# A change to a kernel

A Trainium2 kernel in raw Bass. Each change is traced through the code before it is run; then its result is given, and at the end why.

## The inputs

From the reference program:

~~~python
D_MODEL = 1024
BATCH = 1
SEQ = 512
DEPTH = 1
N_MIXERS = 2
N_META = 16
FOX_HEADS = 16
FOX_HEAD_DIM = D_MODEL // FOX_HEADS
FOX_Q_BLOCK = 128
HGRN_EXPAND = 128
HGRN_HEADS = D_MODEL // HGRN_EXPAND
HGRN_DK = HGRN_EXPAND
HGRN_DV = D_MODEL // HGRN_HEADS
HGRN_CHUNK = 64
FFN_HIDDEN = -(-8 * D_MODEL // (3 * 256)) * 256
N_FOX = (DEPTH + N_MIXERS - 1) // N_MIXERS
N_HGRN = DEPTH // N_MIXERS
EPS = 1e-6
CHUNK = 64
D_CONV = D_MODEL
CONV_K = 31
SSM_EXPAND = 2
D_INNER = SSM_EXPAND * D_MODEL
SSM_HEADDIM = 64
SSM_HEADS = D_INNER // SSM_HEADDIM
SSM_GROUPS = 4
SSM_HPG = SSM_HEADS // SSM_GROUPS
SSM_STATE = 128
SSM_CONV_K = 4
N_BRANCHES = 2
IN_GLU = 2 * D_CONV
IN_Z = D_INNER
IN_XBC = D_INNER + 2 * SSM_GROUPS * SSM_STATE
IN_DT = SSM_HEADS
IN_GATE = N_BRANCHES * D_MODEL
D_IN_PROJ = IN_GLU + IN_Z + IN_XBC + IN_DT + IN_GATE
MOE_GROUPS = 8
MOE_EXPERTS_PER_GROUP = 8
N_EXPERTS = MOE_GROUPS * MOE_EXPERTS_PER_GROUP
MOE_TOP_K = 2
D_FF_EXPERT = D_MODEL // 2
def setup_inputs(seed=0):
    out = dict(first_inputs(seed))
    for name, value in second_inputs(seed + 1).items():
        if name != "x":
            out[name + "_2"] = value
    return out
def setup_inputs(seed=0):
    import zlib
    import numpy as np
    out = dict(_drawn_inputs(seed))
    spreads = {}
    factors = {'attn_norm': 6.557,
     'ffn_norm': 3.544,
     'fox_q_norm': 8.0,
     'fox_k_norm': 8.0,
     'b_ada_2': 2.958,
     'norm1_g_2': 7.913,
     'cv_dw_b_2': 8.0,
     'cv_ln_g_2': 8.0,
     'cv_ln_b_2': 8.0,
     'ssm_conv_b_2': 8.0,
     'd_skip_2': 168.803,
     'ssm_norm_g_2': 8.0,
     'norm2_g_2': 6.317,
     'b_grp_2': 8.0,
     'b_er_2': 8.0,
     'final_g_2': 23.86}
    for name, (base, spread) in spreads.items():
        noise = np.random.default_rng([zlib.crc32(name.encode()), seed]).standard_normal(out[name].shape)
        drawn = base * np.exp(spread * noise) if base else spread * noise
        out[name] = jnp.asarray(drawn.astype(out[name].dtype))
    for name, factor in factors.items():
        out[name] = (out[name] * factor).astype(out[name].dtype)
    return out
~~~

## The kernel

This version passes the check below. Parts that the changes do not touch are left out, as marked.

~~~python
from collections import namedtuple
from contextlib import ExitStack
import numpy as np
import concourse.bass as bass
from concourse import mybir
F32 = mybir.dt.float32
U32 = mybir.dt.uint32
I32 = mybir.dt.int32
F32R = mybir.dt.float32r
ALU = mybir.AluOpType
ACT = mybir.ActivationFunctionType
AX = mybir.AxisListType.X
T = 512
NM = 16
L = T + NM
# ... lines 16 to 23 left out
CONST_COLS = [("ident", 128), ("ones", 128), ("bones", 128), ("ustrict", 128), ("cmask", 128), ("smask", 128),
# ... lines 25 to 41 left out
DMA_SEMS = ["const", "in0", "in1", "in2", "in3", "param", "ol", "c_d", "nck0", "nck1", "w0", "w1", "w2", "w3", "m0", "m1", "m2", "m3", "m4",
            "spill", "sgs0", "sgs1", "yspill", "ysp0", "ysp1", "y01", "ymix", "sgb", "x2b", "rw", "n2d0", "n2d1", "scat",
            "xg0", "xg1", "yo0", "yo1", "g2", "g2b", "acs_d", "ab0", "ab1", "ab2", "out"]
SEMS = ["sq", "sq_used", "dg", "lo_p", "lo_d", "hn", "hnm", "hn_hi", "sc", "gr_hi", "gr_lo", "gr_used",
        "nsq", "nrm", "lp_d", "lp_a", "cscan", "nckm", "qk", "sdone", "pmax", "pexp", "prec", "pnorm", "pv", "o_hi", "o_lo",
# ... lines 47 to 55 left out
class Banks:
    def __init__(self, ps, full, free):
        self.ps, self.full, self.free = ps, full, free
        self.turn, self.count, self.uses = 0, [0] * 8, {}
    def take(self, *key, bank=None, skip=()):
        if bank is None:
            while self.turn % 8 in skip:
                self.turn += 1
            bank = self.turn % 8
            self.turn += 1
# ... lines 66 to 73 left out
    def wait_ge(self, sem, value):
        if self.seen.get(id(sem), 0) < value:
            self.seen[id(sem)] = value
            self.engine.wait_ge(sem, value)
class Count:
    def __init__(self, sem):
        self.sem, self.n = sem, 0
    def next(self):
        self.n += 1
        return self.sem
# ... lines 84 to 109 left out
def bank_table(ps):
# ... lines 111 to 131 left out
    for c in range(2):
# ... lines 133 to 136 left out
        for kk in range(4):
            norm("v", 4 * c + kk, held)
# ... lines 139 to 146 left out
    ps.before = list(ps.count)
# ... lines 148 to 153 left out
    ps.turn = 0
# ... lines 155 to 423 left out
def build_program(nc, a):
    with ExitStack() as ctx:
        sem = {n: ctx.enter_context(nc.semaphore(n)) for n in DMA_SEMS + SEMS}
# ... lines 427 to 435 left out
        A = ctx.enter_context(nc.sbuf_tensor("arena", [128, 32768], F32))
# ... lines 437 to 440 left out
        CBM = ctx.enter_context(nc.sbuf_tensor("cbm", [128, 512], F32))
        ST = ctx.enter_context(nc.sbuf_tensor("stat", [128, 16], F32))
        PS = ctx.enter_context(nc.psum_tensor("ps", [128, 8, 512], F32))
        RR = parts["ring_r"]
        PSF = PS[:, :, :].rearrange("p a b -> p (a b)")
        ps = Banks(PS, full, free)
        bank_table(ps)
        def C(name, r0=0, r1=128):
            at, n = CO[name]
            return CS[r0:r1, at:at + n]
        def P(name, r0=0, r1=128):
            at, n = PO[name]
            return PR[r0:r1, at:at + n]
        def pc(name, k):
            at, _ = PO[name]
            return PR[:, at + k:at + k + 1]
        def view(off, *dims):
            v = A[:, off:off + int(np.prod(dims))]
            if len(dims) == 2:
                v = v.rearrange("p (a b) -> p a b", a=dims[0])
            return v
        def parts_at(off, n):
            return parts[f"r{off}"][:, :].rearrange("p (a b) -> p a b", a=n)
        def cols(x, a_):
            return x.rearrange("p (a b) -> p a b", a=a_)
        ident, ones, bones = C("ident"), C("ones"), C("bones")
        wf = cols(P("wf"), 8)
        loads, grans, GH, GL, ada_load, ssd_load = weight_table(a, RG, RR, wf, cols(P("wdt"), 8), sem)
        gran_done = granule_uses(ps, sem["gr_used"])
        assert len(gran_done) == len(grans)
        last_gran = {ld: t for t, (ld, _) in enumerate(grans)}
        TMP = [SCR[:, 0:528], SCR[:, 528:1056]]
        RST = SCR[:, 1056:1584]
        ACC = [RST, CBM[:, 0:512]]
        MEAN = CBM[:, :]
        SC = SCR[:, 1584:1592]
        MOD = SCR[:, 1592:1640]
        ADAP = view(30080, 1, 512)[:, 0, :]
        hT = view(0, 8, L)
        hnH, hnL = parts_at(4224, 8), parts_at(25984, 8)
        hnm = cols(CBM[:, 0:256], 8)
        kT, v = view(8448, 8, L), view(13696, 4, D)
# ... lines 483 to 489 stand in the diff
        PB = [[SCR[:, 0:528], SCR[:, 528:1056]], [SCR[:, 1056:1584], A[:, 4224:4752]], [A[:, 4752:5280], A[:, 5280:5808]]]
        PT = [view(12672, 2, 512), view(5808, 2, 512)]
        PTM = [view(6832 + 256 * i, 2, 128)[0:NM] for i in range(2)]
        NMX, SUM = CBM[:, 256:320], CBM[:, 320:384]
        fH, fL = parts_at(4224, 8), parts_at(28672, 8)
        RB = A[:, 8320:8832]
        hidH, hidL = parts_at(12416, 12), parts_at(18560, 12)
        AD, ADS = [A[:, 26752 + 512 * i:27264 + 512 * i] for i in range(2)], A[:, 27776:28288]
        HTM = [A[:, 24704 + 512 * i:25216 + 512 * i] for i in range(4)]
        TF = HTM[2:4]
        x2 = view(28672, 8, T)
        n1H, n1L = parts_at(0, 8), parts_at(4096, 8)
        UW = T + 30
        u_rows, cv = view(8192, 8, UW), view(12528, 8, T)
        cvH, cvL = parts_at(8192, 8), parts_at(12528, 8)
        ymix = view(28672, 8, T)
        Bf, Cf, Bt = view(18432, 4, T), view(20480, 4, T), view(22528, 4, 512)
        RAW = [A[:, at:at + 515] for at in (24576, 25092, 16640)] + [SCR[:, 0:515]]
        DT = view(25632, 4, T)[0:32]
        dtT, acsT = DT[:, 0, :], DT[:, 2, :]
        ALOG = P("alog", 0, 32)
        TK = view(27680, 5, 128)
        SGS = [A[:, 17408 + 512 * i:17920 + 512 * i] for i in range(2)]
        xsf, xdt, yT = view(8192, 4, T), view(10240, 4, 512), view(28672, 8, T)
        STS = [A[:, 13312 + 512 * i:13824 + 512 * i] for i in range(3)]
        XD = [A[:, 14848 + 512 * i:15360 + 512 * i] for i in range(2)]
        EB = [A[:, at:at + 512] for at in (15872, 16384, 25632)]
        ZB = [A[:, 16896:17408], A[:, 26144:26656]]
        MB = [view(12288, 2, 512), view(17408, 2, 512), view(26656, 2, 512)]
        CB2 = cols(CBM[:, :], 1).broadcast_to([128, 2, 512])
        ymix2, x2b, y01, SG = view(24576, 8, T), view(0, 8, T), view(8192, 8, T), view(20480, 8, T)
        yH, yL = [parts_at(12288, 8), parts_at(4096, 8)], [parts_at(8192, 8), parts_at(28672, 8)]
        mH, mL = parts_at(16384, 8), parts_at(24576, 8)
        RW = view(8192, 8, 72)
        RWG, RBC = view(9584, 8, 72), A[:, 10608:10680]
        SH2, SC2 = P("mod2r")[:, 0:8], P("mod2r")[:, 8:16]
        LG = view(8768, 4, 72)
        gmax, gidx, emax, eidx, eg, el8 = (view(9088 + o, 4, 8) for o in (0, 32, 64, 96, 128, 200))
        s1, s2, gp, tmp1, tmp2 = (view(9248 + 4 * i, 4, 1) for i in (0, 1, 2, 5, 6))
        msel, OHS, POS = view(9328, 4, 64), view(10096, 4, 64), view(10352, 4, 64)
        OH = [view(9584 + 256 * i, 4, 64) for i in range(2)]
        PRE = cols(SCR[:, 1056:1376], 5)
# ... lines 532 to 545 left out
        h2t = view(4096, 4, D)
        n2t = [A[:, 1024 * tt:1024 * tt + 1024] for tt in range(4)]
        XG = [A[:, 1024 * i:1024 * (i + 1)] for i in range(2)]
        XT = [view(2048 + 1024 * i, 8, 128) for i in range(2)]
        H13 = [A[:, 8192 + 512 * i:8192 + 512 * (i + 1)] for i in range(2)]
        YO = [A[:, 9216 + 512 * i:9216 + 512 * (i + 1)] for i in range(2)]
        HT = [view(10240 + 256 * i, 4, 64) for i in range(2)]
        SL = [view(10752 + 256 * i, 4, 64) for i in range(2)]
        EW = [A[:, 12288 + WC * i:12288 + WC * (i + 1)] for i in range(3)]
        OXG, OXT = XG[0][0:BLK, :], view(2048, 8, BLK)
# ... lines 556 to 565 left out
        def per_head(row, c, g):
            at = c * 32 + 8 * g
            return TK[:, row, at:at + 8].rearrange("p (h d) -> p h d", d=1).broadcast_to([128, 8, 64])
        def pick(n, h, m):
            return C("ident", 0, n)[:, h:h + 1].broadcast_to([n, m])
# ... lines 571 to 637 left out
        def pe(e):
# ... lines 639 to 675 left out
            def filler(out, n):
                for _ in range(n):
                    e.matmul(out, ones[:, 0:64], CS[:, 0:256], start=True, stop=True)
# ... lines 679 to 685 left out
            def sums_by_token(name, off=0):
# ... lines 687 to 693 left out
                for tt in range(4):
                    at = slice(off + 128 * tt, off + 128 * tt + 128)
                    for x in both[0]:
                        m = e.matmul(u.ap[:, tt:tt + 1], x[:, at], ones[:, 0:1], start=x is both[0][0], stop=x is both[0][1])
                    if many == 2:
                        out = u.ap[:, 4 + tt:5 + tt]
                        for x in both[0]:
                            e.matmul(out, x[:, at], C("eps"), start=x is both[0][0], stop=False)
                        for x in both[1]:
                            m = e.matmul(out, x[:, at], ones[:, 0:1], start=False, stop=x is both[1][1])
                m.then_inc(u.full, 1)
                if name == "x":
                    u = ps("xq")
                    w.wait_ge(u.free, u.n)
                    for x in both[0]:
                        m = e.matmul(u.ap[0:NM, 0:1], x[:, 0:NM], ones[:, 0:1], start=x is both[0][0], stop=x is both[0][1])
                    m.then_inc(u.full, 1)
            def spread(name, *key):
# ... lines 712 to 714 left out
                e.matmul(u.ap, ones, RST[:, :T], start=True, stop=True).then_inc(u.full, 1)
            def ada_columns(n):
# ... lines 717 to 719 left out
                for j in range(4):
                    m = e.matmul(u.ap[:, j:j + 1], ADS[:, j * 128:(j + 1) * 128], ones[:, 0:1], start=True, stop=True)
# ... lines 722 to 747 left out
            e.matmul(u.ap[:, 0:NM], ones[0:NM, :], RST[0:NM, T:L], start=True, stop=True).then_inc(u.full, 1)
            fill(2, "k", 0)
            pair([ps("k", 0), ps("k", 1)], XN)
            for c in range(2):
# ... lines 752 to 758 left out
                for j in range(4):
                    m = e.matmul(u.ap[:, 16 * j:16 * j + 16], ADAP[:, j * 128:(j + 1) * 128], C("sel16"), start=True, stop=True)
# ... lines 761 to 768 left out
            for c in range(2):
                ld = grans[9 + 4 * c][0]
                meta(ps("vm", c), ld, RG[:, (ld % 2) * WC:(ld % 2 + 1) * WC].rearrange("p (k n) -> p k n", k=8))
                for kk in range(4):
                    _, wh, wl = granule()
                    for tt in range(4):
                        u = ps("v", c, tt)
                        sl = slice(tt * 128, (tt + 1) * 128)
                        if kk == 0:
                            w.wait_ge(u.free, u.n)
                        for k in range(2):
                            kx = 2 * kk + k
# ... lines 781 to 783 left out
                        if kk == 3:
# ... lines 785 to 787 left out
                    head_norm("v", 4 * c + kk)
# ... lines 789 to 791 left out
                e.matmul(u.ap[0:16], C("sel16"), ADAP, start=True, stop=True).then_inc(u.full, 1)
# ... lines 793 to 885 left out
            def conv_sum(k):
# ... lines 887 to 890 left out
                m = e.matmul(u.ap, ones, cv[:, k, :], start=k == 0, stop=k == 7)
# ... lines 892 to 894 left out
            for q in range(4):
# ... lines 896 to 899 left out
                if q == 1:
# ... lines 901 to 903 left out
                    for c in range(4):
                        m = e.transpose(u.ap[:, c * 32:c * 32 + 32], dtT[:, c * 128:(c + 1) * 128], C("ident", 0, 32)[:, 0:32])
# ... lines 906 to 922 left out
            for c in range(4):
                m = e.transpose(u.ap[0:32, c * 128:(c + 1) * 128], TK[:, 0, c * 32:(c + 1) * 32], ident)
# ... lines 925 to 938 left out
            for c in range(4):
                m = e.transpose(u.ap[:, c * 32:c * 32 + 32], acsT[:, c * 128:(c + 1) * 128], C("ident", 0, 32)[:, 0:32])
# ... lines 941 to 945 left out
            e.matmul(u.ap[:, 0:128], ident[:, 127:128].broadcast_to([128, 128]), TK[:, 1, :], start=True, stop=True).then_inc(u.full, 1)
# ... lines 947 to 1060 left out
            for nt in range(8):
                whole("mo", nt, X=XM)
                if nt == 0:
# ... lines 1064 to 1066 left out
                    for k in range(8):
                        m = e.matmul(u.ap[:, 0:72], modcol(3, k).broadcast_to([128, 128]), RW[:, k, :], start=k == 0, stop=k == 7)
# ... lines 1069 to 1085 left out
            e.matmul(u.ap[:, 0:256], C("ustrict"), OHS.rearrange("p a b -> p (a b)"), start=True, stop=False)
            e.matmul(u.ap[:, 0:256], ones, PRE[:, 0:4, :].rearrange("p a b -> p (a b)"), start=False, stop=True)
            e.matmul(u.ap[:, 256:320], ones, PRE[:, 4, :], start=True, stop=True).then_inc(u.full, 1)
# ... lines 1089 to 1126 left out
            def turn(ex):
# ... lines 1128 to 1144 left out
            for n in range(NE + 2):
# ... lines 1146 to 1150 left out
                if 1 <= n <= NE:
                    turn(n - 1)
# ... lines 1153 to 1156 left out
            def block(at, done):
                loop_wait(e, osem["gather"], done * 16)
                for k in range(8):
                    m = e.transpose(PS[:, 0, k * BLK:(k + 1) * BLK], OXG[:, k * 128:(k + 1) * 128], C("ident", 0, BLK)[:, 0:BLK])
# ... lines 1161 to 1191 left out
        def act(e):
# ... lines 1193 to 1221 left out
            def root(u, name, nk, early=True):
                if name != "x":
                    w.wait_ge(sem["dg"], diags[name] - 1)
                if early:
                    e.activation(ST[:, 12:13], C("eps"), ACT.Sqrt)
                return evict(ST[:, 0:4], u, ACT.Sqrt, src=u.ap[:, 0:4], scale=1.0 / nk, bias=C("eps"))
            def head_norm(stage, j):
                done, new = norm_at(stage, j)
                if done is not None:
                    w.wait_ge(sem["nrm"], done)
                    for seg, (s0, n) in enumerate(SEGL if done < 8 else SEGT):
                        u = ps("nm", done, seg)
                        evict(RST[:, s0:s0 + n], u, ACT.Sqrt, src=u.ap[:, :n], scale=1.0 / 64, bias=C("eps"))
                if new is not None:
                    if new < 8:
                        x, n, u = kT[:, new, :], L, ps("k", new)
# ... lines 1238 to 1253 left out
            e.activation(ST[:, 12:13], C("eps"), ACT.Sqrt)
            for k in range(8):
                w.wait_ge(sem[f"in{k // 2}"], 16)
                square_row("x", k, hT[:, k, :], L)
            split_to(0)
            root(ps("x"), "x", D, early=False)
            u = ps("xq")
            evict(ST[0:NM, 4:5], u, ACT.Sqrt, src=u.ap[0:NM, 0:1], scale=1.0 / D, bias=C("eps", 0, NM))
            split_to(1)
            for k in range(8):
                w.wait_ge(sem["hn"], k + 1)
                e.activation(hnH[:, k, :], TMP[k % 2][:, NM:L], ACT.Copy).then_inc(sem["hn_hi"], 1)
            w.wait_ge(sem["param"], 16)
            e.activation(SC, P("c"), ACT.Silu).then_inc(sem["sc"], 1)
            w.wait_ge(sem["hn"], 8)
            for c in range(2):
                split_to(4 * c + 3)
                if c:
                    to_adap(ps("km", c), ps("ks", c))
                for nt in range(4 * c, 4 * c + 4):
                    next_tile()
                    evict(kT[:, nt, NM:L], ps("k", nt), ACT.Copy)
                    head_norm("k", nt)
                    if nt == 1:
                        to_adap(ps("km", 0), ps("ks", 0))
            next_tile()
            u = ps("f", 0)
            evict(FL[:, 0, NM:L], u, ACT.Identity, src=u.ap[0:16], bias=P("bf", 0, 16))
            u = ps("f", 1)
            evict(FL[:, 0, 0:NM], u, ACT.Identity, src=u.ap[0:16, :NM], bias=P("bf", 0, 16))
            w.wait_ge(sem["lp_d"], 1)
            e.activation(FL[:, 1, :], FL[:, 1, :], ACT.Exp).then_inc(sem["lp_a"], 1)
            for c in range(2):
                split_to(used[0] + 3)
                to_adap(ps("vm", c), ps("vs", c))
                for kk in range(4):
                    next_tile()
                    if kk == 3:
                        for tt in range(4):
                            evict(v[:, tt, c * 512:(c + 1) * 512], ps("v", c, tt), ACT.Copy)
                    head_norm("v", 4 * c + kk)
            for nt in range(8):
                next_tile()
                evict(qT[:, nt, :], ps("q", nt), ACT.Copy)
# ... lines 1298 to 1303 stand in the diff
            for m in range(32 + 3):
                if 2 <= m < 34:
                    u = ps("t", m - 2)
                    at = 128 * ((m - 2) % 4 + 1)
                    if m >= 4:
                        w.wait_ge(*pv_done(m - 4))
                    w.wait_ge(u.full, u.n + 1)
                    evict(PT[m % 2][:, :, 0:at], u, ACT.Copy, src=PS[:, 4:6, 0:at])
                    u = ps("tm", m - 2)
                    evict(PTM[m % 2], u, ACT.Copy, src=cols(u.ap[0:NM, 0:256], 2))
                if m < 32:
                    ln = NM + 128 * (m % 4 + 1)
                    for hh in range(2):
                        pb, n = PB[m % 3][hh][:, :ln], 2 * m + hh
                        w.wait_ge(sem["pmax"], n + 1)
                        e.activation(pb, pb, ACT.Exp, bias=NMX[:, n:n + 1], accum_out=SUM[:, n:n + 1]).then_inc(sem["pexp"], 1)
                if m >= 3 and (m - 3) % 4 == 3:
                    i = (m - 3) // 4
                    u = ps("o", i)
                    w.wait_ge(u.free, u.n + 1)
                    e.activation(oH[:, i, :], gT[:, i, :], ACT.Copy).then_inc(sem["o_hi"], 1)
            def square_after(u, name, k, src):
                w.wait_ge(u.free, u.n + 1)
                square_row(name, k, src, T)
            def high_fn(k):
                w.wait_ge(sem["hn"], 8 + k + 1)
                e.activation(fH[:, k, :], TF[k % 2], ACT.Copy).then_inc(sem["hn_hi"], 1)
            for nt in range(8):
                next_tile()
                if nt >= 2:
                    square_after(ps("op", nt - 2), "fn", nt - 2, hT[:, nt - 2, NM:L])
                if nt >= 1:
                    high_fn(nt - 1)
            square_after(ps("op", 6), "fn", 6, hT[:, 6, NM:L])
            high_fn(7)
            square_after(ps("op", 7), "fn", 7, hT[:, 7, NM:L])
            split_to(used[0] + 3)
            root(ps("fn"), "fn", D)
            evict(RB, ps("fnb"), ACT.Copy)
            def squares_fin(k):
                square_after(ps("fo", 1, k), "fin", k, hT[:, k, NM:L])
                square_row("fin", k, hT[:, k, NM:L], T, 1, pc("final_norm", k))
            for half, (k0, nk) in enumerate(HALVES):
# ... lines 1347 to 1363 left out
            e.activation(ST[:, 12:13], C("eps"), ACT.Sqrt)
# ... lines 1365 to 1367 left out
            e.activation(ST[:, 4:8], u.ap[:, 4:8], ACT.Sqrt, scale=1.0 / D, bias=C("eps2"))
            evict(ST[:, 8:12], u, ACT.Sqrt, src=u.ap[:, 0:4], scale=1.0 / D, bias=C("eps"))
# ... lines 1370 to 1384 left out
            for q in range(4):
# ... lines 1386 to 1393 left out
                if q == 3:
                    w.wait_ge(sem["lp_d"], 2)
                    e.activation(TK[:, 1, :], TK[:, 1, :], ACT.Exp).then_inc(sem["lp_a"], 1)
# ... lines 1397 to 1438 left out
            evict(TK[:, 1, :], u, ACT.Copy, src=u.ap[:, 0:128])
# ... lines 1440 to 1445 left out
            evict(TK[:, 2, :], u, ACT.Copy, src=u.ap[:, 0:128])
            next_tile()
            w.wait_ge(sem["tk_d"], 1)
            e.activation(TK[:, 3, :], TK[:, 3, :], ACT.Exp).then_inc(sem["tk2"], 1)
            e.activation(TK[:, 4, :], TK[:, 2, :], ACT.Exp).then_inc(sem["tk2"], 1)
# ... lines 1451 to 1462 left out
            def pair_a(g, i):
# ... lines 1464 to 1466 left out
                for hh in range(2):
                    for c in range(4):
                        sl, at = slice(c * 128, (c + 1) * 128), c * 32 + 2 * p + hh
                        e.activation(m[:, hh, sl], m[:, hh, sl], ACT.Relu, bias=TK[:, 1, at:at + 1], scale=-1.0).then_inc(sem["mrel"], 1)
# ... lines 1471 to 1575 left out
            e.activation(ST[:, 12:13], C("eps"), ACT.Sqrt)
# ... lines 1577 to 1602 left out
            for n in range(NE + 1):
                if n == 2:
                    for i in range(2):
                        w.wait_ge(sem[f"n2d{i}"], 32)
                        at = 2 * D + 512 * i
                        e.dma_start(G2[64 * i:64 * i + 64, :], a["g2_d"][:, at:at + 512].broadcast_to([64, 512])).then_inc(sem["g2b"], 16)
                    e.dma_start(FG, a["final_g"].broadcast_to([128, D])).then_inc(sem["param"], 16)
# ... lines 1610 to 1623 left out
            e.activation(SS, C("tok"), ACT.Sqrt).then_inc(sem["fc_a"], 1)
# ... lines 1625 to 1628 left out
            for tt in range(4):
# ... lines 1630 to 1633 left out
                e.activation(SS[:, tt:tt + 1], SS[:, tt:tt + 1], ACT.Sqrt, scale=1.0 / D, bias=C("eps")).then_inc(sem["fc_a"], 1)
# ... lines 1635 to 1637 left out
        def dve(e):
            w = Once(e)
            d = Count(sem["dve_c"])
            def last():
                w.wait_ge(d.sem, d.n)
# ... lines 1643 to 1647 left out
            def diagonal(r):
                return e.tensor_tensor(cols(RST[:, :T], 4), cols(ident, 1).broadcast_to([128, 4, 128]),
                                       r.rearrange("p (a b) -> p a b", b=1).broadcast_to([128, 4, 128]), ALU.mult).then_inc(sem["dg"], 1)
# ... lines 1651 to 1656 left out
                return ub.ap
            def add_squares(name, k, n=T, i=0):
                rows0, adds0, nk = sums[name]
                many = n_sums.get(name, 1)
                w.wait_ge(sem["sq"], rows0 + many * k + i + 1)
                if k >= 2:
                    w.wait_ge(sem["sq_used"], adds0 + many * (k - 2) + i + 1)
                acc = ACC[i][:, :n]
                e.tensor_tensor(acc, acc, square_of(name, k, i)[:, :n], ALU.add).then_inc(sem["sq_used"], 1)
            def low(name, k, dst, src, hi, hi_sem, value):
                w.wait_ge(hi_sem, value)
                e.tensor_tensor(dst, src, hi.bitcast(F32), ALU.subtract).then_inc(lows[name, k][0], 1)
            def head_norm(stage, j):
                i = norm_at(stage, j)[0]
                if i is None:
                    return
                k = i < 8
                x, gain, n = (kT[:, i, :], pc("kg", 0), L) if k else (qT[:, i - 8, :], pc("qg", 0), T)
                root_inverse([ps("nm", i, seg) for seg in range(2 if k else 1)], n)
                w.wait_ge(sem["param"], 16)
                e.scalar_tensor_tensor(x, x, gain, RST[:, :n], ALU.mult, ALU.mult).then_inc(sem["nrm"], 1)
            def two_back():
                w.wait_ge(d.sem, d.n - 1)
            def ada(n):
                i, aw = ada_load[n]
                w.wait_ge(sem["sc"], 1)
                w.wait_ge(loads[i].slot, loads[i].value)
                for k in range(8):
                    acc = AD[k % 2]
                    if k < 2:
                        e.tensor_scalar(acc, aw[:, k, :], SC[:, k:k + 1], None, ALU.mult).then_inc(d.next(), 1)
                    else:
                        two_back()
                        e.scalar_tensor_tensor(acc, aw[:, k, :], SC[:, k:k + 1], acc, ALU.mult, ALU.add).then_inc(d.next(), 1)
                last()
                e.tensor_tensor(ADS, AD[0], AD[1], ALU.add).then_inc(sem["adv"], 1)
            def mod(n):
                u = ps("adb", n)
                w.wait_ge(u.full, u.n + 1)
                o = PO["bada"][0] + 4 * n
                e.tensor_tensor(MOD[:, 4 * n:4 * n + 4], u.ap[:, 0:4], PR[:, o:o + 4], ALU.add).then_inc(u.free, 1)
            def log1p_exp(z, u):
# ... lines 1699 to 1705 stand in the diff
                e.reciprocal(s, s).then_inc(d.next(), 1)
                last()
                e.tensor_tensor(u, u, s, ALU.mult).then_inc(d.next(), 1)
                last()
# ... lines 1710 to 1718 stand in the diff
                e.tensor_scalar(q, q, 2.0, None, ALU.mult).then_inc(d.next(), 1)
                last()
            e.memset(hnm[:, :, NM:32], 0.0).then_inc(d.next(), 1)
            for k in range(1, 7):
                add_squares("x", k, L)
            u, ub, um = ps("x"), ps("xb"), ps("xm")
            w.wait_ge(u.free, u.n + 1)
            e.reciprocal(ST[:, 0:4], ST[:, 0:4]).then_inc(d.next(), 1)
            w.wait_ge(ps("xq").free, ps("xq").n + 1)
            e.reciprocal(ST[0:NM, 4:5], ST[0:NM, 4:5]).then_inc(d.next(), 1)
            last()
            diagonal(ST[:, 0:4])
            e.tensor_scalar(RST[0:NM, T:L], C("ident", 0, NM)[:, 0:NM], ST[0:NM, 4:5], None, ALU.mult).then_inc(sem["dg"], 1)
            w.wait_ge(sem["param"], 16)
            w.wait_ge(ub.full, ub.n + 1)
            w.wait_ge(um.full, um.n + 1)
            def low_x(k):
                if k in on_dve["x"]:
                    low("x", k, hnL[:, k, :], TMP[k % 2][:, NM:L], hnH[:, k, :], sem["hn_hi"], k + 1)
            for k in range(8):
                if k >= 2:
                    w.wait_ge(*lows["x", k - 2])
                e.scalar_tensor_tensor(TMP[k % 2][:, NM:L], hT[:, k, NM:L], pc("attn_norm", k), ub.ap, ALU.mult, ALU.mult).then_inc(sem["hn"], 1)
                e.scalar_tensor_tensor(hnm[:, k, 0:NM], hT[:, k, 0:NM], pc("attn_norm", k), um.ap[:, 0:NM], ALU.mult, ALU.mult).then_inc(sem["hnm"], 1)
                if k >= 1:
                    low_x(k - 1)
            w.wait_ge(sem["hn"], 8)
            e.sem_inc(ub.free, 1)
            w.wait_ge(sem["hnm"], 8)
            e.sem_inc(um.free, 1)
            low_x(7)
            e.tensor_scalar(pc("qg", 0), pc("qg", 0), 0.125, None, ALU.mult).then_inc(d.next(), 1)
            for c in range(2):
                for nt in range(4 * c, 4 * c + 4):
                    head_norm("k", nt)
                u = ps("ks", c)
                w.wait_ge(u.full, u.n + 1)
                e.tensor_copy(kT[:, 4 * c:4 * c + 4, 0:NM], cols(u.ap[:, 0:64], 4)).then_inc(u.free, 1)
            for i in range(2):
# ... lines 1758 to 1771 stand in the diff
            for nt in range(8):
                head_norm("q", nt)
            for nt in range(2):
                head_norm("g", nt)
            w.wait_ge(sem["nrm"], 16)
            w.wait_ge(ps("g", 7).full, ps("g", 7).n + 1)
            for m in range(32 + 3):
                if m < 32:
                    i, qt = divmod(m, 4)
                    ln = NM + 128 * (qt + 1)
                    if m >= 3:
                        ut = ps("tm", m - 3)
                        w.wait_ge(ut.full, ut.n + 1)
                    w.wait_ge(sem["nckm"], i + 1)
                    w.wait_ge(sem["qk"], m + 1)
                    for hh in range(2):
                        pb, lf, at = PB[m % 3][hh], nck(i)[:, hh, :], 1024 * hh
                        e.tensor_tensor(pb[:, 0:ln - 128], PSF[:, at:at + ln - 128], lf[:, 0:ln - 128], ALU.add).then_inc(d.next(), 1)
                        ins = e.tensor_tensor(pb[:, ln - 128:ln], PSF[:, at + ln - 128:at + ln], lf[:, 400 + 128 * qt:528 + 128 * qt], ALU.add)
                        ins.then_inc(sem["sdone"] if hh else d.next(), 1)
                if 1 <= m < 33:
                    w.wait_ge(sem["pexp"], 2 * m)
                    e.reciprocal(SUM[:, 2 * m - 2:2 * m], SUM[:, 2 * m - 2:2 * m]).then_inc(sem["prec"], 1)
                if m < 32:
                    last()
                    w.wait_ge(sem["sdone"], m + 1)
                    for hh in range(2):
                        n = 2 * m + hh
                        e.tensor_reduce(NMX[:, n:n + 1], PB[m % 3][hh][:, :ln], AX, ALU.max, negate=True).then_inc(sem["pmax"], 1)
                if m >= 3 and (m - 3) % 4 == 3:
                    i = (m - 3) // 4
                    u, ug = ps("o", i), ps("g", i)
                    w.wait_ge(ug.free, ug.n + 1)
                    w.wait_ge(u.full, u.n + 1)
                    e.tensor_tensor(gT[:, i, :], u.ap, gT[:, i, :], ALU.mult).then_inc(u.free, 1)
            def low_fn(k):
                if k in on_dve["fn"]:
                    low("fn", k, fL[:, k, :], TF[k % 2], fH[:, k, :], sem["hn_hi"], 8 + k + 1)
            for nt in range(8):
                u = ps("op", nt)
                w.wait_ge(u.full, u.n + 1)
                e.tensor_tensor(hT[:, nt, NM:L], hT[:, nt, NM:L], u.ap, ALU.add).then_inc(u.free, 1)
# ... lines 1814 to 1816 left out
                e.tensor_scalar(TF[nt % 2], hT[:, nt, NM:L], pc("ffn_norm", nt), None, ALU.mult).then_inc(sem["hn"], 1)
# ... lines 1818 to 1833 left out
            for half, (k0, nk) in enumerate(HALVES):
# ... lines 1835 to 1850 left out
                for nt in range(8):
# ... lines 1852 to 1855 left out
                    e.tensor_tensor(hT[:, nt, NM:L], hT[:, nt, NM:L], u.ap, ALU.add).then_inc(u.free, 1)
# ... lines 1857 to 1860 left out
                    if half == 1:
                        w.wait_ge(u.free, u.n + 1)
                        e.tensor_scalar(x2[:, nt, :], hT[:, nt, NM:L], pc("final_norm", nt), None, ALU.mult).then_inc(sem["x2"], 1)
# ... lines 1864 to 1876 left out
            def low_n1(k):
                w.wait_ge(sem["n1_hi"], k + 1)
                e.scalar_tensor_tensor(n1L[:, k, :], TMP[k % 2][:, :T], modcol(0, k), n1H[:, k, :].bitcast(F32), ALU.add, ALU.subtract).then_inc(lows["n1", k][0], 1)
# ... lines 1880 to 1902 left out
            w.wait_ge(u.full, u.n + 1)
            e.memset(u_rows[:, :, 0:30], 0.0).then_inc(sem["uzero"], 1)
            for i in range(3):
                e.memset(RAW[i][:, 0:3], 0.0).then_inc(d.next(), 1)
            w.wait_ge(sem["n1_hi"], 8)
            for k in (6, 7):
                w.wait_ge(*lows["n1", k])
            e.memset(RAW[3][:, 0:3], 0.0).then_inc(d.next(), 1)
            last()
            accs = [ps("taps", j).ap for j in range(2)]
            for j in range(2):
                u = ps("taps", j)
                w.wait_ge(u.free, u.n)
                e.sem_inc(u.full, 1)
            for q in range(4):
                pair = 2 * q, 2 * q + 1
                w.wait_ge(sem["uzero"], 1)
                for nt in pair:
                    ua, ub = ps("ua", nt), ps("ub", nt)
                    dst = u_rows[:, nt, 30:UW]
                    w.wait_ge(ua.free, ua.n + 1)
                    w.wait_ge(ub.full, ub.n + 1)
                    e.tensor_tensor(dst, dst, ub.ap, ALU.mult).then_inc(ub.free, 1)
                if q == 3:
                    short_conv(2 * q, [Cf[:, nt - 4, :] for nt in pair], accs)
                    w.wait_ge(sem["xbc"], 8)
                for i in range(31):
                    for nt, acc in zip(pair, accs):
                        w0 = PO["cvw"][0] + 31 * nt + i
                        if i == 0:
                            w.wait_ge(ps("ub", nt).free, ps("ub", nt).n + 1)
                            m = e.tensor_scalar(acc, u_rows[:, nt, 0:T], PR[:, w0:w0 + 1], pc("cvb", nt), ALU.mult, ALU.add)
                        else:
                            two_back() if i < 30 or nt % 2 == 0 else last()
                            m = e.scalar_tensor_tensor(acc if i < 30 else cv[:, nt, :], u_rows[:, nt, i:i + T], PR[:, w0:w0 + 1], acc, ALU.mult, ALU.add)
                        m.then_inc(d.next() if i < 30 else sem["cv"], 1)
                w.wait_ge(sem["cv"], 2 * q + 2)
                if q < 3:
                    short_conv(2 * q, [(Bf, Cf)[nt // 4][:, nt % 4, :] for nt in pair], accs)
                if q == 1:
                    u = ps("dtt")
                    w.wait_ge(u.full, u.n + 1)
                    e.tensor_copy(TK[:, 0, :], u.ap[:, 0:128]).then_inc(u.free, 1)
# ... lines 1946 to 1952 stand in the diff
                e.sem_inc(ps("taps", j).free, 1)
            u = ps("acc")
            w.wait_ge(sem["alog"], 1)
            w.wait_ge(u.full, u.n + 1)
            e.tensor_scalar(DT[:, 1, :], u.ap[0:32], ALOG, -1.0, ALU.mult, ALU.mult).then_inc(u.free, 1)
            u = ps("red")
            w.wait_ge(u.free, u.n + 1)
            w.wait_ge(sem["cv"], 8)
            for k in range(8):
                e.tensor_tensor(cv[:, k, :], cv[:, k, :], MEAN, ALU.subtract).then_inc(sem["cvc"], 1)
                if k >= 2:
                    add_squares("ln", k - 1)
            w.wait_ge(ps("acc").free, ps("acc").n + 1)
            for c in range(4):
                sl = slice(c * 128, (c + 1) * 128)
                e.tensor_tensor_scan(DT[:, 2, sl], C("ones", 0, 32), DT[:, 1, sl], 0.0, ALU.mult, ALU.add).then_inc(sem["acs"], 1)
            ub = ps("lnb")
            w.wait_ge(sem["cvc"], 8)
            r = factors(ps("ln"), ub, ST[:, 0:4])
            for k in range(10):
                if k < 8:
                    e.tensor_tensor(cv[:, k, :], cv[:, k, :], r, ALU.mult).then_inc(sem["cvn"], 1)
                if k == 8:
                    w.wait_ge(sem["cvn"], 8)
                    e.sem_inc(ub.free, 1)
                if k - 2 in on_dve["ln"]:
                    j = k - 2
                    low("ln", j, cvL[:, j, :], cv[:, j, :], cvH[:, j, :], sem["cv_hi"], j + 1)
            for n in (8, 10):
                for i in range(4):
                    for nt in (n, n + 1):
                        u, acc = ps("xbc", nt), RAW[nt % 2][:, 3:3 + T]
                        s0 = PO["scw"][0] + 4 * (nt - 8)
                        if i == 0:
                            w.wait_ge(sem["xbc"], n)
                            w.wait_ge(u.full, u.n + 1)
                            e.tensor_scalar(acc[:, 0:3], ones[:, 0:3], pc("scb", nt - 8), None, ALU.mult).then_inc(d.next(), 1)
                            m = e.tensor_scalar(acc[:, 3:T], u.ap[:, 0:T - 3], PR[:, s0:s0 + 1], pc("scb", nt - 8), ALU.mult, ALU.add)
                        else:
                            two_back() if i < 3 or nt == n else last()
                            dst = (u.ap if i == 3 else acc)[:, 3 - i:T]
                            m = e.scalar_tensor_tensor(dst, u.ap[:, 0:T - 3 + i], PR[:, s0 + i:s0 + i + 1], acc[:, 3 - i:T], ALU.mult, ALU.add)
                        m.then_inc(d.next() if i < 3 else sem["xbc"], 1)
            for nt in range(8):
# ... lines 1997 to 2000 left out
                if nt == 1:
                    for name in ("sb", "sc"):
                        w.wait_ge(ps(name).free, ps(name).n + 1)
                    e.tensor_tensor(TK[:, 3, :], TK[:, 2, :], TK[:, 1, :], ALU.subtract).then_inc(sem["tk_d"], 1)
# ... lines 2005 to 2062 left out
            for g in range(4):
                u = ps("cb", g)
                w.wait_ge(u.full, u.n + 1)
                sm = cols(C("smask"), 1).broadcast_to([128, 4, 128])
# ... lines 2067 to 2127 left out
            e.tensor_tensor(RWG, RW, SC.rearrange("p (a b) -> p a b", b=1).broadcast_to([128, 8, 72]), ALU.mult).then_inc(sem["rwg"], 1)
# ... lines 2129 to 2139 left out
            bc = lambda x, n: x.broadcast_to([128, 4, n])
# ... lines 2141 to 2160 left out
            e.tensor_tensor(eg, LG[:, :, 0:8], bc(gmax[:, :, 0:1], 8), ALU.subtract).then_inc(sem["rt_d"], 1)
            last()
            e.tensor_tensor(el8, cols(C("iota8"), 1).broadcast_to([128, 4, 8]), bc(gidx[:, :, 0:1], 8), ALU.is_equal).then_inc(d.next(), 1)
            last()
            for tt in range(4):
                e.tensor_tensor(cols(msel[:, tt, :], 8), cols(LG[:, tt, 8:72], 8),
                                el8[:, tt, :].rearrange("p (a b) -> p a b", b=1).broadcast_to([128, 8, 8]), ALU.mult).then_inc(d.next(), 1)
# ... lines 2168 to 2182 left out
            i64 = cols(C("iota64"), 1).broadcast_to([128, 4, 64])
# ... lines 2184 to 2193 left out
            for i in range(2):
                val = C("val")[:, 4 * i:4 * i + 4].rearrange("p (a b) -> p a b", b=1)
# ... lines 2196 to 2203 left out
            places = C("iota64").rearrange("p (o b a) -> p o a b", o=1, b=4).broadcast_to([128, 4, 16, 4])
            for i, seat in enumerate((tmp1, tmp2)):
                two_back() if i == 0 else last()
                e.tensor_tensor(SEAT[:, i].rearrange("p t (a b) -> p t a b", b=4), places,
                                seat.rearrange("p t (a b) -> p t a b", b=1).broadcast_to([128, 4, 16, 4]), ALU.is_equal).then_inc(sem["seat"], 1)
# ... lines 2209 to 2222 left out
            e.scalar_tensor_tensor(YF, u.ap[:, 0:NE], C("half"), EMPTY, ALU.add, ALU.add).then_inc(u.free, 1)
# ... lines 2224 to 2231 left out
            e.tensor_tensor_scan(INC, ones[:, 0:64], NB, 0.0, ALU.mult, ALU.add).then_inc(d.next(), 1)
            last()
            e.tensor_tensor(VV, INC, NB, ALU.subtract).then_inc(d.next(), 1)
            last()
            e.tensor_scalar(VV, VV, float(BLK), -float(BLK), ALU.mult, ALU.add).then_inc(d.next(), 1)
            e.tensor_scalar(NB, INC, C("tok")[:, 0:1], None, ALU.is_le).then_inc(d.next(), 1)
            last()
            e.tensor_reduce(KEEP[:, 24:25], NB, AX, ALU.add).then_inc(sem["kp"], 1)
            vb = cols(VV, 1).broadcast_to([128, 4, 64])
# ... lines 2241 to 2252 left out
            e.tensor_scalar(VALU[:, 0, 0:4], C("tok"), 0.0, None, ALU.add).then_inc(sem["slot"], 1)
            e.tensor_scalar(VALU[:, 0, 4:8], C("tok"), 0.0, None, ALU.add).then_inc(sem["slot"], 1)
            e.tensor_scalar(VALU[:, 1, :], C("val"), -1.0, None, ALU.add).then_inc(sem["slot"], 1)
            e.tensor_scalar(VALU[:, 2, :], C("val"), 1023.0, None, ALU.add).then_inc(sem["slot"], 1)
# ... lines 2257 to 2264 left out
            e.tensor_tensor(eg, emax, bc(emax[:, :, 0:1], 8), ALU.subtract).then_inc(sem["rt_d"], 1)
# ... lines 2266 to 2280 left out
            def by_row(x, n):
                return x.rearrange("p (a b) -> p a b", b=1).broadcast_to([128, x.shape[1], n])
# ... lines 2283 to 2339 left out
        def pool(e):
            w = Once(e)
            t_next = [0]
            def split_to(last):
                while t_next[0] <= min(last, len(grans) - 1):
# ... lines 2345 to 2347 left out
                    e.tensor_tensor(GL[t], grans[t][1], GH[t].bitcast(F32), ALU.subtract).then_inc(sem["gr_lo"], 1)
# ... lines 2349 to 2353 left out
            def low(dst, src, hi, hi_sem, value, done):
                w.wait_ge(hi_sem, value)
                e.tensor_tensor(dst, src, hi.bitcast(F32), ALU.subtract).then_inc(done, 1)
# ... lines 2357 to 2361 left out
            for name in ("tok_d", "row0_d", "row1_d"):
                e.dma_start(a[name].rearrange("(p n) o -> p (n o)", p=128), ones[:, 0:OVER * BLK // 128].bitcast(U32)).then_inc(sem["ol"], 16)
            split_to(1)
            normed_low("x", 8, lambda k: hnL[:, k, :], lambda k: TMP[k % 2][:, NM:L], lambda k: hnH[:, k, :], sem["hn_hi"])
            split_to(3)
            tiles(8 + 1 + 8 + 8 + 5)
            mask = cols(C("cmask"), 1).broadcast_to([128, 4, 128])
# ... lines 2369 to 2462 left out
                e.sem_inc(osem["next"], 1)
            over_blocks(e, over_count(e), block)
        def sp(e):
            w = Once(e)
            pairs_after = dict(zip(ssd_load[1:] + [ssd_load[-1] + 1], ((0, 1, 2, 3), (4, 5), (6, 7), (8, 9), (10, 11), (12, 13), (14,), (15,))))
            def spread(p):
# ... lines 2469 to 2480 left out
                e.dma_start(MB[p % 3], rows[:, 2 * p:2 * p + 2].broadcast_to([128, 2, T])).then_inc(done, 16)
                for hh in range(2):
                    e.dma_start(EB[p % 3][64 * hh:64 * hh + 64, :], a["acs_d"][2 * p + hh:2 * p + hh + 1].broadcast_to([64, T])).then_inc(done, 16)
# ... lines 2484 to 2489 left out
            def nck_rows(p):
                for at, c0, n in ((0, 0, 400), (400, NM, T)):
                    src = a["c_d"].rearrange("(o h) n -> o h n", o=1)[:, 2 * p:2 * p + 2, c0:c0 + n].broadcast_to([128, 2, n])
                    e.dma_start(nck(p)[:, :, at:at + n], src).then_inc(sem[f"nck{p % 2}"], 16)
            for i, ld in enumerate(loads):
# ... lines 2495 to 2497 left out
                if i == 9:
                    w.wait_ge(sem["c_d"], 16)
# ... lines 2500 to 2508 left out
                if i == 5:
                    w.wait_ge(sem["cscan"], 1)
                    e.dma_start(a["c_d"], cT).then_inc(sem["c_d"], 16)
# ... lines 2512 to 2536 left out
                loop_wait(e, osem["next"], done)
# ... lines 2538 to 2549 left out
            e.sem_inc(osem["next"], 1)
            over_blocks(e, n, block)
            e.wait_ge(osem["next"], n + 1)
# ... lines 2553 to 2565 left out
def shape_constants():
# ... lines 2567 to 2572 left out
    put("ones", 1.0)
# ... lines 2574 to 2588 left out
def lay_params(x):
# ... lines 2590 to 2615 left out
    put("rb", np.broadcast_to(np.concatenate([x["b_grp_2"][0], x["b_er_2"][0]])[None], (128, 72)))
# ... lines 2617 to 2619 left out
def arrays(x):
    xt = np.concatenate([x["meta_tokens"], x["x"][0]], axis=0)
    return {
        "consts": shape_constants(),
        "params": lay_params(x),
        "xT": np.ascontiguousarray(xt.T.reshape(8, 128, L).transpose(1, 0, 2)),
# ... lines 2626 to 2631 left out
def declare(nc, arr):
    a = {k: nc.dram_tensor("in_" + k, v.shape, mybir.dt.from_np(v.dtype), kind="ExternalInput").ap() for k, v in arr.items()}
    a["out"] = nc.dram_tensor("out_0", (T, D), F32, kind="ExternalOutput").ap()
    for name, shape, dt in (("c_d", (16, L), F32), ("acs_d", (32, T), F32), ("x2_d", (128, 8, T), F32), ("ymix_d", (128, 8, T), F32), ("y01_d", (128, 8, T), F32), ("sg_d", (128, 8, T), F32), ("n2_d", (T, D), F32), ("g2_d", (1, 3 * D), F32),
# ... lines 2636 to 2647 left out
~~~

## The check

Each version is built for the chip and then run in the instruction-level simulator with its race detector on. The run must end, and the outputs must be finite and agree with the reference within bounds. A version can fail by a data race, a semaphore race, a deadlock, NaN or inf, wrong values, a read of memory that it has not written, or a refusal by the build. The simulator fills memory that was never written with NaN and refuses most reads of bytes that still belong to an earlier tile.

## Change 1, to the kernel above

~~~diff
--- before.py
+++ after.py
@@ -483,7 +483,7 @@
         vm = view(31184, 1, D)[0:NM, 0, :]
         qT, gT = view(17792, 8, T), view(21888, 8, T)
         oH, oL = parts_at(8448, 8)[:, :, 0:T], parts_at(17792, 8)
-        FL = view(30656, 4, L)[0:16]
+        FL = view(23872, 4, L)[0:16]
         cT = FL[:, 0, :]
         NCK = [view(25984 + 1824 * i, 2, 912) for i in range(2)]
         NCK0 = cols(RG[:, WC:WC + 1824], 2)
@@ -1298,6 +1298,7 @@
                 head_norm("q", nt)
             for nt in range(8):
                 next_tile()
+                w.wait_ge(sem["c_d"], 16)
                 evict(gT[:, nt, :], ps("g", nt), ACT.Sigmoid)
                 if nt < 2:
                     head_norm("g", nt)
@@ -1699,7 +1700,7 @@
                 e.tensor_scalar(u, z, -1.0, None, ALU.mult).then_inc(d.next(), 1)
                 last()
                 e.tensor_tensor(u, u, z, ALU.min).then_inc(sem["lp_d"], 1)
-            def log1p_rest(u, s, q, turn):
+            def log1p_ratio(u, s, q, turn):
                 w.wait_ge(sem["lp_a"], turn)
                 e.tensor_scalar(s, u, 2.0, None, ALU.add).then_inc(d.next(), 1)
                 last()
@@ -1710,9 +1711,11 @@
                 e.tensor_tensor(s, u, u, ALU.mult).then_inc(d.next(), 1)
                 last()
                 e.tensor_scalar(q, s, 1.0 / 17, None, ALU.mult).then_inc(d.next(), 1)
-                for c in (15, 13, 11, 9, 7, 5, 3):
+            def log1p_terms(s, q, *terms):
+                for c in terms:
                     last()
                     e.scalar_tensor_tensor(q, q, 1.0 / c, s, ALU.add, ALU.mult).then_inc(d.next(), 1)
+            def log1p_end(u, q):
                 last()
                 e.scalar_tensor_tensor(q, q, 1.0, u, ALU.add, ALU.mult).then_inc(d.next(), 1)
                 last()
@@ -1758,14 +1761,23 @@
                 u = ps("f", i)
                 w.wait_ge(u.free, u.n + 1)
             log1p_exp(FL[:, 0, :], FL[:, 1, :])
-            log1p_rest(FL[:, 1, :], FL[:, 2, :], FL[:, 3, :], 1)
-            e.scalar_tensor_tensor(FL[:, 1, :], FL[:, 0, :], 0.0, FL[:, 3, :], ALU.min, ALU.subtract).then_inc(d.next(), 1)
-            last()
-            e.tensor_tensor_scan(cT, C("ones", 0, 16)[:, 0:1].broadcast_to([16, L]), FL[:, 1, :], 0.0, ALU.mult, ALU.subtract).then_inc(sem["cscan"], 1)
-            w.wait_ge(sem["cscan"], 1)
+            def forget_part(j):
+                if j == 4:
+                    log1p_ratio(FL[:, 1, :], FL[:, 2, :], FL[:, 3, :], 1)
+                if j == 5:
+                    log1p_terms(FL[:, 2, :], FL[:, 3, :], 15, 13, 11, 9)
+                if j == 6:
+                    log1p_terms(FL[:, 2, :], FL[:, 3, :], 7, 5, 3)
+                if j == 7:
+                    log1p_end(FL[:, 1, :], FL[:, 3, :])
+                    e.scalar_tensor_tensor(FL[:, 1, :], FL[:, 0, :], 0.0, FL[:, 3, :], ALU.min, ALU.subtract).then_inc(d.next(), 1)
+                    last()
+                    e.tensor_tensor_scan(cT, C("ones", 0, 16)[:, 0:1].broadcast_to([16, L]), FL[:, 1, :], 0.0, ALU.mult, ALU.subtract).then_inc(sem["cscan"], 1)
+                    w.wait_ge(sem["cscan"], 1)
             for c in range(2):
                 for kk in range(4):
                     head_norm("v", 4 * c + kk)
+                    forget_part(4 * c + kk)
                 u = ps("vs", c)
                 w.wait_ge(u.full, u.n + 1)
                 e.tensor_copy(vm[:, c * 512:(c + 1) * 512], u.ap[0:16]).then_inc(u.free, 1)
@@ -1946,7 +1958,9 @@
                     w.wait_ge(u.free, u.n + 1)
                     log1p_exp(TK[:, 0, :], TK[:, 1, :])
                 if q == 2:
-                    log1p_rest(TK[:, 1, :], TK[:, 2, :], TK[:, 3, :], 2)
+                    log1p_ratio(TK[:, 1, :], TK[:, 2, :], TK[:, 3, :], 2)
+                    log1p_terms(TK[:, 2, :], TK[:, 3, :], 15, 13, 11, 9, 7, 5, 3)
+                    log1p_end(TK[:, 1, :], TK[:, 3, :])
                     e.scalar_tensor_tensor(TK[:, 0, :], TK[:, 0, :], 0.0, TK[:, 3, :], ALU.max, ALU.add).then_inc(sem["acs"], 1)
             w.wait_ge(sem["xbc"], 8)
             for j in range(2):
~~~

### Trace

1. Hunks in order.
 - `FL` moves from `view(30656, 4, L)[0:16]` to `view(23872, 4, L)[0:16]`, and `cT` moves with it.
 - ACT gains `w.wait_ge(sem["c_d"], 16)` in the g loop, before each gT evict.
 - `log1p_rest` becomes `log1p_ratio`, `log1p_terms` and `log1p_end`.
 - The FL tail moves into `forget_part(j)`, called after `head_norm("v", j)` for j = 0..7. It touches FL rows 0 to 3, `dve_c`, `lp_a` and `cscan`.
 - The TK caller at q == 2 makes the three new calls in a row.

2. Bytes of the new FL. L = 528, so 4 * 528 = 2112 columns, 23872..25984, on partitions 0..15. Neighbours: hT 0..4224, hnH 4224..8320, kT 8448..12672, v 13696..17792, qT 17792..21888, gT 21888..25984, hnL 25984..30080, ADAP 30080..30592. FL ends exactly where hnL starts. It lies inside gT: (23872 - 21888) / 512 = 3.875, so it covers the end of gT tile 3 and tiles 4 to 7. `TF`, `HTM`, `RAW`, `x2` and the part at 24576 also touch this area, but the printed uses come after attention. Only gT is a live rival.

3. Why move it? `vm` is 31184..32208 on rows 0..15, inside the old FL (30656..32768). `e.tensor_copy(vm[:, c * 512:...])` for c = 0 now runs between part 3 and part 4, while FL rows 0 and 1 still hold needed values. With the old address it would have overwritten FL row 1 (31184..31712). At the new address they are disjoint. The old DMA of cT has no reader left there either.

4. Can gT overwrite FL too early? The first evict, nt = 0, writes 21888..22400 and does not overlap. nt = 3 writes 23424..23936 and hits cT. ACT waits `c_d` ≥ 16 before nt = 0, and `Once` makes the later trips free. The only printed increment is SP's `e.dma_start(a["c_d"], cT).then_inc(sem["c_d"], 16)`, issued after `w.wait_ge(sem["cscan"], 1)`. The Trainium skill's DMA page says that only the full 16 means the whole DMA is done, and 16 is what is awaited. So the DMA read of cT is ordered before the gT writes.

5. Are the DVE accesses of FL rows 1 to 3 covered as well? In part 7 the `scalar_tensor_tensor` reads rows 0 and 3 and increments `dve_c`; `last()` waits for it; then the scan reads row 1, writes cT and increments `cscan`. The chain `cscan` -> SP -> DMA -> `c_d` -> ACT therefore carries every earlier access. ACT's own writes (two evicts into row 0, Exp on row 1) precede DVE's `u.free` and `lp_a` waits. Ordered.

6. Data before read: row 0 is filled by `FL[:, 0, NM:L]` and `FL[:, 0, 0:NM]`, the full 528. Row 1 comes from `log1p_exp`, still before the v loop. ACT waits `lp_d` 1 before v and then increments `lp_a`. That wait asks nothing of the moved code.

7. Does the split of the series keep its waits? Part 4: `w.wait_ge(sem["lp_a"], 1)`, s = u + 2, last, reciprocal, last, u = u * s, last, s = u * u, last, q = s / 17 with `dve_c` increment. Part 5 starts each of 15, 13, 11, 9 with `last()`; part 6 does 7, 5, 3; part 7's `log1p_end` begins with `last()`, multiplies by u, last, doubles q, last. Coefficients in order are 15, 13, 11, 9, 7, 5, 3, the old tuple. Between parts `head_norm` runs; it may raise `d.n`, but `last()` waits for the current `d.n`, which is at least the needed count. The VectorE page warns that same-engine read-after-write needs a semaphore, and each such pair has one. `head_norm` works on kT and RST, not FL.

8. The TK caller: ratio with turn 2, seven terms, end. The instruction stream equals the old one, and the following `scalar_tensor_tensor` comes after the `last()` closing `log1p_end`. `log1p_rest` has no remaining printed caller.

9. Is there a cycle through `cscan`? It is now raised only after `head_norm("v", 7)`. SP waits for it at i == 5 in its load loop, so could v need load 5? `grans[9 + 4 * c]` starts v at granule 9; `meta` views WC as 8 × 512, so a load holds 4 granules. k takes granules 0..7 (loads 0, 1), f is granule 8 from `wf` in the params, v takes 9..12 and 13..16 (loads 2, 3), q takes 17..24 (loads 4, 5). This numbering rests on f having no load; `weight_table` is left out. It fits `NCK0` in ring slot 1 with the nck work at i == 9, also slot 1, after g's load 7.

10. How far ahead does ACT split? It starts v with `split_to(used[0] + 3)`: used 9 gives 12, used 13 gives 16. `next_tile` is left out; if it keeps that lead, at j = 7 it reaches granule 20, the last of load 4. Load 5 (granule 21) is needed first in the q loop. Then DVE can finish part 7 without load 5. Load 5's ring slot needs load 3 consumed, which v itself does. Whether SP issues load 5 before or after the `cscan` wait sits in left-out lines, and either works under this numbering.

11. Is there a cycle through ACT's `c_d` wait? ACT stops at g nt = 0. `c_d` needs DVE parts 4 to 7. These need `lp_a`, raised before v, and ACT's `nm` evicts for v, all earlier on ACT. DVE head norms for q come later and hold back none of this. SP has passed i == 5 once load 5's slot is free. The nck rows, which also wait `c_d`, come at i == 9, and g's loads 6 and 7 come before them. No cycle.

12. Legality: FL keeps 16 partitions starting at 0, with 4-byte elements at word offsets. The q*s, s and scan forms are the old ones. `c_d` is raised once and awaited at 16 by two engines, so no other increment can meet the wait. PSUM banks are untouched: the `f` banks are still released by the ACT evicts.

13. Weighing: the riskiest new access is the gT evict at nt = 3..7 over cT and FL, closed by `w.wait_ge(sem["c_d"], 16)` behind `cscan` and the scan's `last()`. The residual risk is a hang if the left-out load numbering puts load 5 ahead of the end of v; the printed evidence points to load 4 as the furthest needed. The forecast is that the version passes.

Verdict before the run: it passes the check (chance of passing: 86 in 100).

### Result

The version passed the check. It also gave the right result on a Trainium2 chip.

## Why change 1 passed

A near version produced NaN or inf:

~~~text
NonfiniteError: arena has 1 nonfinite elements, 0.011837121212121212%
~~~

From that version to this one:

~~~diff
--- before.py
+++ after.py
@@ -484,5 +484,5 @@
         qT, gT = view(17792, 8, T), view(21888, 8, T)
         oH, oL = parts_at(8448, 8)[:, :, 0:T], parts_at(17792, 8)
-        FL = view(30656, 4, L)[0:16]
+        FL = view(23872, 4, L)[0:16]
         cT = FL[:, 0, :]
         NCK = [view(25984 + 1824 * i, 2, 912) for i in range(2)]
@@ -1299,4 +1299,5 @@
             for nt in range(8):
                 next_tile()
+                w.wait_ge(sem["c_d"], 16)
                 evict(gT[:, nt, :], ps("g", nt), ACT.Sigmoid)
                 if nt < 2:
~~~

The split leaves FL live across the v loop. With c = 0, `e.tensor_copy(vm[:, c * 512:(c + 1) * 512], u.ap[0:16])` runs after `forget_part(3)` and before `log1p_ratio` in part 4. It writes columns 31184..31696. In the near version FL starts at 30656, so row 1, which holds the Exp result, is 31184..31712: the copy replaces 512 of its 528 columns.

`log1p_ratio` then computes u / (u + 2) on vm values that may be negative. Near -2 the ratio is huge or infinite, and its square is raised further by the series. The message fits: 0.011837121212121212% is 1 in 8448, and 8448 = 16 * 528, one FL row's size. It does not name the instruction; the reciprocal or the series is likely. Before the split the whole FL chain ended before any vm copy, which protected the old address.

`view(23872, 4, L)` ends at 25984, clear of vm, but covers gT from tile 3 on. ACT's `w.wait_ge(sem["c_d"], 16)` before the gT evicts keeps that safe: `cscan` follows the scan, SP's DMA of cT follows `cscan`, and the DMA page of the Trainium skill says the full 16 means all data landed. The near run shows only what the address prevents; the new address without the wait is not run.

The trace in hindsight. Step 3 decided it, naming the c = 0 vm copy over FL row 1 at 31184..31712; steps 4 and 5 closed the new overlap with gT. Step 2 is false in naming `x2` among the views that touch the new FL range: `x2 = view(28672, 8, T)` is 28672..32768, clear of 23872..25984. Nothing later in the trace rests on it. Step 11 is false in "SP has passed i == 5 once load 5's slot is free": the code there also waits `w.wait_ge(sem["cscan"], 1)`. The conclusion survives, since `cscan` needs only DVE parts 4 to 7 and what precedes them. Steps 9 and 10 rested on left-out `weight_table` and `next_tile`; the pass shows that no hang follows, though it does not show the exact load numbering or whether load 5 is issued before the `cscan` wait.

To carry over. When a computation is spread through a later loop, compare the column range of every buffer it keeps live with each write that now falls between its parts. If a buffer moves to avoid one, check that the new range's next writer waits for the last reader, a DMA included.
